# A change to a kernel

A Trainium2 kernel in Tile for eight cores. Each change is traced through the code before it is run; then its result is given, and at the end why.

## The inputs

From the reference program:

~~~python
D_MODEL = 1024
BATCH = 1
SEQ = 1024
DEPTH = 1
CHUNK = 64
Q_BLOCK = 128
PLE_DIM = 256
GLA_HEADS = 4
GLA_DK = D_MODEL // 8
GLA_DV = D_MODEL // 4
GLA_LOWRANK = 16
GLA_TAU = 16.0
SB_HEADS = 8
SB_DH = D_MODEL // 8
GLA_QK = GLA_HEADS * GLA_DK
GLA_V = GLA_HEADS * GLA_DV
SB_W = SB_HEADS * SB_DH
EPS = 1e-6
kernel_name = "hybrid_gla_stickbreak_gated_block"
_drawn_inputs = setup_float32
def setup_float32(seed: int = 0) -> dict:
    key = jax.random.key(0)
    ks = jax.random.split(key, 16)
    d_in = _d_in()
    f32 = jnp.float32
    def nrm(k, shape, fan_in):
        return jax.random.normal(k, shape, f32) * (fan_in ** -0.5)
    def gain(k, shape):
        return 1.0 + 0.05 * jax.random.normal(k, shape, f32)
    return {
        "x": jax.random.normal(ks[0], (BATCH, SEQ, D_MODEL), f32),
        "p": jax.random.normal(ks[1], (DEPTH, BATCH, SEQ, PLE_DIM), f32),
        "g_mix": gain(ks[2], (DEPTH, D_MODEL)),
        "w_in": nrm(ks[3], (DEPTH, D_MODEL, d_in), D_MODEL),
        "w_alpha": nrm(ks[4], (DEPTH, GLA_LOWRANK, GLA_QK), GLA_LOWRANK),
        "b_alpha": 0.5 + 0.1 * jax.random.normal(ks[5], (DEPTH, GLA_QK), f32),
        "g_gla_out": gain(ks[6], (DEPTH, GLA_HEADS, GLA_DV)),
        "w_out_gla": nrm(ks[7], (DEPTH, GLA_V, D_MODEL), GLA_V),
        "w_out_sb": nrm(ks[8], (DEPTH, SB_W, D_MODEL), SB_W),
        "w_out": nrm(ks[9], (DEPTH, D_MODEL, D_MODEL), D_MODEL),
        "g_ple": gain(ks[10], (DEPTH, D_MODEL)),
        "w_ple_gate": nrm(ks[11], (DEPTH, D_MODEL, D_MODEL), D_MODEL),
        "w_ple": nrm(ks[12], (DEPTH, PLE_DIM, D_MODEL), PLE_DIM),
        "g_final": gain(ks[13], (D_MODEL,)),
    }
def setup_float32(seed=0):
    import zlib
    import numpy as np
    out = dict(_drawn_inputs(seed))
    spreads = {}
    factors = {'b_alpha': 4.586, 'g_gla_out': 3.976, 'g_ple': 20.903}
    for name, (base, spread) in spreads.items():
        noise = np.random.default_rng([zlib.crc32(name.encode()), seed]).standard_normal(out[name].shape)
        drawn = base * np.exp(spread * noise) if base else spread * noise
        out[name] = __import__('jax').numpy.asarray(drawn.astype(out[name].dtype))
    for name, factor in factors.items():
        out[name] = (out[name] * factor).astype(out[name].dtype)
    return out
def setup_inputs():
    return {k: jnp.asarray(v).astype(jnp.bfloat16) for k, v in setup_float32(0).items()}
~~~

## The kernel

This version passes the check below. Parts that the changes do not touch are left out, as marked.

~~~python
import numpy as np
import concourse.bass as bass
import concourse.tile as tile
from concourse import libnrt, mybir
from concourse.masks import make_identity
from concourse.kernels.custom_comms.mesh import (
    tile_mesh_allgather_device,
    tile_mesh_alltoall_device,
)
BF = mybir.dt.bfloat16
F16 = mybir.dt.float16
F32 = mybir.dt.float32
ACTF = mybir.ActivationFunctionType
ALU = mybir.AluOpType
GROUPS = [list(range(8))]
EPS = 1e-6
CLAMP = 40.0
OFF_QA, OFF_KA, OFF_VA, OFF_LR, OFF_GA = 0, 512, 1024, 2048, 2064
OFF_QB, OFF_KB, OFF_VB, OFF_GB, OFF_M = 3088, 4112, 5136, 6160, 7184
def input_shard_spec():
    pair = ("core_a", "core_b")
    return {
        "w_alpha": (None, None, pair),
        "b_alpha": (None, pair),
        "g_gla_out": (None, pair, None),
    }
def kernel(tc, ins, outs):
# ... lines 28 to 37 left out
    with ExitStack() as st:
        cp = st.enter_context(tc.sbuf_pool(name="const", bufs=1))
        wp = st.enter_context(tc.sbuf_pool(name="wts", bufs=1))
        big = st.enter_context(tc.sbuf_pool(name="big", bufs=1))
        KB = 1024
        RX, RM, RH, RW, RT = 0, 16 * KB, 48 * KB, 64 * KB, 86 * KB
        RB = 94 * KB
        sp = st.enter_context(tc.sbuf_pool(name="sp", bufs=1))
        sb = st.enter_context(tc.sbuf_pool(name="sb", bufs=3))
        pacc = st.enter_context(tc.psum_pool(name="pacc", bufs=3))
        pz = st.enter_context(tc.psum_pool(name="pz", bufs=4))
        po = st.enter_context(tc.psum_pool(name="po", bufs=1))
        xt = []
        def xload(i):
            t = big.tile([128, 1024], BF, name=f"xt{i}", offset=RX + i * 2 * KB)
            nc.sync.dma_start(out=t[:], in_=x_d[i * 128:(i + 1) * 128, :])
            xt.append(t)
        wnext = [RW]
        def wload(off, n, name):
            t = big.tile([128, 8, n], BF, name=name, offset=wnext[0])
            wnext[0] += 16 * n
            nc.sync.dma_start(out=t[:], in_=w_in[:, :, bass.ds(off, n)])
            return t
        pm = cp.tile([8, 128], BF, name="pm")
        prow = cp.tile([11, 128], BF, name="prow")
# ... lines 63 to 67 left out
        wgb = wload(OFF_GB + pid * 128, 128, "wgb")
        wkb = wload(OFF_KB + pid * 128, 128, "wkb")
# ... lines 70 to 73 left out
        wqb = wload(OFF_QB + pid * 128, 128, "wqb")
        wga = wload(OFF_GA + head * 256, 256, "wga")
        wvb = wload(OFF_VB + pid * 128, 128, "wvb")
        wlr = wp.tile([128, 8, 16], BF, name="wlr")
        nc.sync.dma_start(out=wlr[:], in_=w_in[:, :, OFF_LR:OFF_LR + 16])
        wal = wp.tile([16, 128], BF, name="wal")
# ... lines 80 to 86 left out
        x_own = sp.tile([128, 1024], BF, name="x_own")
        p_own = sp.tile([128, 256], BF, name="p_own")
# ... lines 89 to 91 left out
        flag_t = nc.inline_tensor(np.tile(np.array([[0.0], [1.0]], np.float32), (4, 128)).reshape(8, 128), name="flagtab")
        flag = cp.tile([128, 1], F32, name="flag")
        nc.sync.dma_start(out=flag[:], in_=flag_t[bass.ds(pid, 1), :].rearrange("o p -> p o"))
        wm = big.tile([128, 8, 2048], BF, name="wm", offset=RM)
        nc.sync.dma_start(out=wm[:], in_=w_in[:, :, OFF_M:OFF_M + 2048])
        def wfull(key, name, k=8, off=None):
            t = wp.tile([128, k, 1024], BF, name=name) if off is None else big.tile([128, k, 1024], BF, name=name, offset=off)
            nc.sync.dma_start(out=t[:], in_=ins[key][0].rearrange("(k p) c -> p k c", p=128))
            return t
        wpl = wfull("w_ple", "wpl", 2)
        wos = wfull("w_out_sb", "wos")
        gfin = cp.tile([128, 1024], BF, name="gfin")
        nc.sync.dma_start(out=gfin[:], in_=ins["g_final"][:].unsqueeze(0).to_broadcast([128, 1024]))
        ident = cp.tile([128, 128], BF, name="ident")
        make_identity(nc, ident[:])
        mhalf = cp.tile([128, 1], F32, name="mhalf")
        nc.gpsimd.memset(mhalf[:], -0.5)
        identf = cp.tile([128, 128], F32, name="identf")
        nc.gpsimd.tensor_copy(out=identf[:], in_=ident[:])
        onesm = cp.tile([128, 128], F32, name="onesm")
        nc.gpsimd.memset(onesm[:], 1.0)
        nc.scalar.preload_act_table_set("sigmoid_and_others")
        def rows_to_cols(rows, n, name):
            pt = pz.tile([128, 8, 128], BF, name="pt", tag="z")
            nc.tensor.transpose(pt[:, 0, 0:(n + 1) // 2 * 2][:, 0:n], rows[:], ident[0:n, 0:n])
            c = cp.tile([128, n], F32, name=name)
            nc.vector.tensor_copy(out=c[:], in_=pt[:, 0, 0:n])
            return c
        NOSYNC = mybir.DependencyInfo(mybir.DependencyClass.NoSync, mybir.DependencyReason.DATA)
        def after(inst, *prev):
            for q in prev:
                tc.add_manual_dep(inst.ins, q.ins.name, NOSYNC, reason="activation table order")
            return inst
        sig_insts, exp_insts, pre = [], [], []
        def act_el(**kw):
            i = after(nc.scalar.activation(**kw), pre[0])
            exp_insts.append(i)
            return i
        def rms_rs(src, name, n=1024):
            junk = sb.tile([128, 1024], BF, name="junk", bufs=1)
            ss = sb.tile([128, 1], F32, name="ss", bufs=4)
            nc.scalar.activation(out=junk[:], in_=src, func=ACTF.Square, accum_out=ss[:])
            rs = sb.tile([128, 1], F32, name="rs", bufs=4)
            nc.gpsimd.tensor_scalar(out=rs[:], in0=ss[:], scalar1=1.0 / n, scalar2=EPS, op0=ALU.mult, op1=ALU.add)
            nc.gpsimd.tensor_tensor(out=rs[:], in0=rs[:], in1=mhalf[:], op=ALU.pow)
            return rs
        def transpose_to(dst, src, gain):
            pt = pz.tile([128, 8, 128], BF, name="pt", tag="z")
            for k in range(8):
                nc.tensor.transpose(pt[:, k, :], src[:, k * 128:(k + 1) * 128], ident[:])
            if gain is None:
                nc.vector.tensor_copy(out=dst, in_=pt[:])
            else:
                nc.vector.tensor_tensor(out=dst, in0=pt[:], in1=gain.unsqueeze(2).to_broadcast([128, 8, 128]), op=ALU.mult)
        hT = big.tile([128, 8, 1024], BF, name="hT", offset=RH)
        hTo = sp.tile([128, 8, 128], BF, name="hTo")
        def norm_tile(src, dst):
            rs = rms_rs(src[:], "x")
            xn = big.tile([128, 1024], BF, name="xn", offset=RW + 4 * KB)
            nc.vector.tensor_scalar(out=xn[:], in0=src[:], scalar1=rs[:], scalar2=None, op0=ALU.mult)
            transpose_to(dst, xn, gm)
        ssx = cp.tile([128, 8], F32, name="ssx")
        rsn = cp.tile([128, 8], F32, name="rsn")
        rsB = sp.tile([128, 1024], F32, name="rsB")
        def raw_tile(i):
            transpose_to(hT[:, :, i * 128:(i + 1) * 128], xt[i], gm)
            junk = sb.tile([128, 1024], BF, name="junk", bufs=1)
            nc.scalar.activation(out=junk[:], in_=xt[i][:], func=ACTF.Square, accum_out=ssx[:, i:i + 1])
        def rs_half(hf):
            sl = slice(hf * 4, hf * 4 + 4)
            nc.gpsimd.tensor_scalar(out=rsn[:, sl], in0=ssx[:, sl], scalar1=1.0 / 1024, scalar2=EPS, op0=ALU.mult, op1=ALU.add)
            nc.gpsimd.tensor_tensor(out=rsn[:, sl], in0=rsn[:, sl], in1=mhalf[:].to_broadcast([128, 4]), op=ALU.pow)
            dg = sb.tile([128, 4, 128], F32, name="dg", tag="zc", bufs=4)
            nc.gpsimd.tensor_tensor(out=dg[:], in0=identf[:].unsqueeze(1).to_broadcast([128, 4, 128]),
                                    in1=rsn[:, sl].unsqueeze(2).to_broadcast([128, 4, 128]), op=ALU.mult)
            ps = pacc.tile([128, 512], F32, name="acc")
            nc.tensor.matmul(ps[:], lhsT=onesm[:], rhs=dg[:].rearrange("p a b -> p (a b)"), start=True, stop=True)
            nc.vector.tensor_copy(out=rsB[:, hf * 512:(hf + 1) * 512], in_=ps[:])
        def projT(w, col, m, src, lo, n=512):
            ps = pacc.tile([128, 512], F32, name="acc")
            for k in range(8):
                nc.tensor.matmul(ps[:m, :n], lhsT=w[:, k, col:col + m], rhs=src[:, k, lo:lo + n],
                                 start=(k == 0), stop=(k == 7))
            return ps
        xoff = [RX]
        def xtmp(name):
            t = big.tile([128, 512], F32, name=name, offset=xoff[0])
            xoff[0] += 2 * KB
            return t
        def silu_from(ps, rsb, gain, name):
            g = xtmp(name + "_g")
            nc.vector.tensor_tensor(out=g[:], in0=ps, in1=rsb, op=ALU.mult)
            e = xtmp(name + "_e")
            sig_insts.append(nc.scalar.activation(out=e[:], in_=g[:], func=ACTF.Sigmoid))
            r = sp.tile([128, 512], BF, name=name)
            if gain is None:
                nc.gpsimd.tensor_tensor(out=r[:], in0=g[:], in1=e[:], op=ALU.mult)
            else:
                nc.vector.scalar_tensor_tensor(out=r[:], in0=g[:], scalar=gain, in1=e[:], op0=ALU.mult, op1=ALU.mult)
            return r
        scale = 128.0 ** -0.5
        sgb, sga = [], []
        qTb = sp.tile([128, 1024], BF, name="qTb")
        kTb = sp.tile([128, 1024], BF, name="kTb")
        def sb_gate(hf):
            sl = slice(hf * 512, (hf + 1) * 512)
            ps = projT(wgb, 0, 128, hT, hf * 512)
            sgb.append(silu_from(ps[:], rsB[:, sl], None, f"sgb{hf}"))
        def sb_k(hf):
            sl = slice(hf * 512, (hf + 1) * 512)
            ps = projT(wkb, 0, 128, hT, hf * 512)
            nc.vector.tensor_tensor(out=kTb[:, sl], in0=ps[:], in1=rsB[:, sl], op=ALU.mult)
        def sb_q(hf):
            sl = slice(hf * 512, (hf + 1) * 512)
            ps = projT(wqb, 0, 128, hT, hf * 512)
            nc.vector.scalar_tensor_tensor(out=qTb[:, sl], in0=ps[:], scalar=scale, in1=rsB[:, sl], op0=ALU.mult, op1=ALU.mult)
        gm = rows_to_cols(pm, 8, "gm")
        for i in range(4):
            raw_tile(i)
        rs_half(0)
        sb_gate(0)
        sb_k(0)
        for i in range(4, 8):
            raw_tile(i)
        rs_half(1)
        sb_q(0)
        sb_gate(1)
        ntri = cp.tile([128, 128], F16, name="ntri")
# ... lines 220 to 222 left out
        nones = cp.tile([128, 128], F16, name="nones")
        nc.gpsimd.memset(nones[:], -1.0)
        ones = cp.tile([128, 128], BF, name="ones")
        nc.gpsimd.memset(ones[:], 1.0)
        m01 = cp.tile([128, 128], F16, name="m01")
# ... lines 228 to 230 left out
        mneg = cp.tile([128, 128], BF, name="mneg")
# ... lines 232 to 234 left out
        mpast = cp.tile([128, 4, 128], mybir.dt.int8, name="mpast")
        mfut = cp.tile([128, 4, 128], mybir.dt.int8, name="mfut")
        tm = sb.tile([128, 4, 128], BF, name="tm", tag="q2", bufs=2)
# ... lines 238 to 242 left out
        tm2 = sb.tile([128, 4, 128], BF, name="tm2", tag="q2", bufs=2)
# ... lines 244 to 248 left out
        rmask = cp.tile([128, 8, 64], F32, name="rmask")
        nc.gpsimd.memset(rmask[:], 1.0)
        nc.gpsimd.memset(rmask[:, :, 0:1], 0.0)
        epsb = cp.tile([128, 1], F32, name="epsb")
        nc.gpsimd.memset(epsb[:], EPS)
        oneb = cp.tile([128, 1], F32, name="oneb")
        nc.gpsimd.memset(oneb[:], 1.0)
        pcol = rows_to_cols(prow, 11, "pcol")
        gple, bal, gg = pcol[:, 0:8], pcol[:, 8:9], pcol[:, 9:11]
        hTh = big.tile([128, 8, 512], BF, name="hTh", offset=RT)
        nc.vector.tensor_copy(out=hTh[:], in_=hT[:, :, bass.ds((vpid % 2) * 512, 512)])
        rsBh = sp.tile([128, 512], F32, name="rsBh")
        nc.vector.tensor_copy(out=rsBh[:], in_=rsB[:, bass.ds((vpid % 2) * 512, 512)])
        rsnh = cp.tile([128, 4], F32, name="rsnh")
        nc.vector.tensor_copy(out=rsnh[:], in_=rsn[:, bass.ds((vpid % 2) * 4, 4)])
        for b in range(2):
            ps = projT(wga, b * 128, 128, hTh, 0)
            sga.append(silu_from(ps[:], rsBh[:], gg[:, b:b + 1], f"sga{b}"))
        pre.append(after(nc.scalar.preload_act_table_set("natural_log_exp_and_others"), *sig_insts))
        sb_k(1)
        sb_q(1)
        vb = sp.tile([128, 8, 128], BF, name="vb")
        def sb_v(b2):
            ps = pacc.tile([128, 512], F32, name="acc")
            for bb in range(4):
                b = b2 * 4 + bb
                for k in range(8):
                    nc.tensor.matmul(ps[:, bb * 128:(bb + 1) * 128], lhsT=hT[:, k, b * 128:(b + 1) * 128],
                                     rhs=wvb[:, k, :], start=(k == 0 and bb == 0), stop=(k == 7), skip_group_check=True)
            nc.vector.tensor_tensor(out=vb[:, b2 * 4:b2 * 4 + 4, :], in0=ps[:].rearrange("p (a b) -> p a b", b=128),
                                    in1=rsn[:, b2 * 4:b2 * 4 + 4].unsqueeze(2).to_broadcast([128, 4, 128]), op=ALU.mult)
        sendB = sp.tile([128, 8, 128], BF, name="sendB")
        sendA = sp.tile([128, 8, 128], BF, name="sendA")
        def sb_attend(g):
            oT = po.tile([128, 512], F32, name="oT")
            lacc = sb.tile([128, 512], F16, name="lacc", tag="lacc", bufs=2)
            nc.gpsimd.memset(lacc[:], 0.0)
            jmax = 4 * g + 3
            for j in range(jmax, -1, -1):
                t0 = max(512 * g, 128 * j)
                n = 512 * (g + 1) - t0
                o0 = t0 - 512 * g
                diag = 128 * j >= 512 * g
                z = pz.tile([128, 512], F32, name="z", tag="z")
                kj = kTb[:, j * 128:(j + 1) * 128]
                nc.tensor.matmul(z[:, :n], lhsT=kj, rhs=qTb[:, t0:t0 + n], start=True, stop=True, skip_group_check=True)
                zc = sb.tile([128, 512], F32, name="zc", tag="zc", bufs=4)
                nc.vector.tensor_scalar(out=zc[:, :n], in0=z[:, :n], scalar1=CLAMP, scalar2=None, op0=ALU.min)
                act_el(out=zc[:, :n], in_=zc[:, :n], func=ACTF.Exp)
                act_el(out=zc[:, :n], in_=zc[:, :n], func=ACTF.Ln, bias=oneb[:])
                L = sb.tile([128, 512], F16, name="L", tag="L", bufs=3)
                nc.vector.tensor_tensor(out=L[:, :n], in0=zc[:, :n], in1=z[:, :n], op=ALU.max)
                if diag:
                    nc.vector.tensor_tensor(out=L[:, 0:128], in0=L[:, 0:128], in1=m01[:], op=ALU.mult)
                    nc.tensor.matmul(z[:, 0:128], lhsT=ident[:], rhs=mneg[:], start=False, stop=True, skip_group_check=True)
                nc.tensor.matmul(z[:, :n], lhsT=ntri[:], rhs=L[:, :n], start=False, stop=True, skip_group_check=True)
                if j < jmax:
                    nc.tensor.matmul(z[:, :n], lhsT=nones[:], rhs=lacc[:, o0:o0 + n], start=False, stop=True, skip_group_check=True)
                w = sb.tile([128, 512], BF, name="w", tag="w", bufs=2)
                act_el(out=w[:, :n], in_=z[:, :n], func=ACTF.Exp)
                if j > 0:
                    nc.gpsimd.tensor_tensor(out=lacc[:, o0:o0 + n], in0=lacc[:, o0:o0 + n], in1=L[:, :n], op=ALU.add)
                nc.tensor.matmul(oT[:, o0:o0 + n], lhsT=vb[:, j, :], rhs=w[:, :n], start=(j == jmax), stop=(j == 0),
                                 skip_group_check=True)
            s = sgb[g]
            nc.vector.tensor_tensor(out=sendB[:, :, g * 64:64 + g * 64], in0=oT[:].rearrange("p (s t) -> p s t", t=64),
                                    in1=s[:].rearrange("p (s t) -> p s t", t=64), op=ALU.mult)
        sm = big.tile([128, 4, 512], BF, name="sm", offset=RW + 8 * KB)
        def m_proj(q):
            ps = pacc.tile([128, 512], F32, name="acc")
            for k in range(8):
                nc.tensor.matmul(ps[:], lhsT=hTo[:, k, :], rhs=wm[:, k, q * 512:(q + 1) * 512], start=(k == 0), stop=(k == 7))
            nc.vector.tensor_copy(out=sm[:, q, :], in_=ps[:])
        sb_v(0)
        sb_attend(0)
        def softplus_neg(u, bias):
            xoff[0] = RX
            ny = xtmp("ny")
            nc.vector.tensor_scalar(out=ny[:], in0=u, scalar1=-1.0, scalar2=bias, op0=ALU.mult, op1=ALU.add)
            zc = xtmp("nzc")
            nc.vector.tensor_scalar(out=zc[:], in0=ny[:], scalar1=CLAMP, scalar2=None, op0=ALU.min)
            act_el(out=zc[:], in_=zc[:], func=ACTF.Exp)
            act_el(out=zc[:], in_=zc[:], func=ACTF.Ln, bias=oneb[:])
            spt = xtmp("spt")
            nc.vector.tensor_tensor(out=spt[:], in0=zc[:], in1=ny[:], op=ALU.max)
            return spt
        nbal = cp.tile([128, 1], F32, name="nbal")
        nc.gpsimd.tensor_scalar(out=nbal[:], in0=bal, scalar1=-1.0, scalar2=None, op0=ALU.mult)
        ps = projT(wlr, 0, 16, hTh, 0)
        lrT = big.tile([16, 512], BF, name="lrT", offset=RX + 14 * KB)
        nc.vector.tensor_tensor(out=lrT[:], in0=ps[:16, :], in1=rsBh[:16, :], op=ALU.mult)
        ups = pacc.tile([128, 512], F32, name="acc")
        nc.tensor.matmul(ups[:], lhsT=wal[:], rhs=lrT[:], start=True, stop=True)
        spt = softplus_neg(ups[:], nbal[:])
        cs = big.tile([128, 8, 64], F32, name="cs", offset=RX + 8 * KB)
# ... lines 344 to 346 left out
        eb = sp.tile([128, 8, 64], F32, name="eb")
        enb = sp.tile([128, 8, 64], F32, name="enb")
# ... lines 349 to 352 left out
        ctot = cp.tile([128, 8], F32, name="ctot")
        nc.vector.tensor_copy(out=ctot[:], in_=cs[:, :, 63])
        cinc = cp.tile([128, 9], F32, name="cinc")
        nc.vector.memset(cinc[:, 0:1], 0.0)
        onesf = cp.tile([128, 8], F32, name="onesf")
# ... lines 358 to 360 left out
        dpre = cp.tile([128, 8], F32, name="dpre")
        act_el(out=dpre[:], in_=cinc[:, 0:8], func=ACTF.Exp, scale=-1.0 / 16)
        ebr = big.tile([128, 512], F32, name="ebr", offset=RX + 10 * KB)
        enbr = big.tile([128, 512], F32, name="enbr", offset=RX + 12 * KB)
# ... lines 365 to 367 left out
        kd = sp.tile([128, 512], BF, name="kd")
        ki = sp.tile([128, 512], BF, name="ki")
        nc.vector.tensor_tensor(out=kd[:], in0=kps[:], in1=enbr[:], op=ALU.mult)
        nc.vector.tensor_tensor(out=ki[:], in0=kps[:], in1=ebr[:], op=ALU.mult)
        ke = sp.tile([128, 8, 64], BF, name="ke")
# ... lines 373 to 375 left out
        keT = sp.tile([128, 2, 4, 128], BF, name="keT")
        nc.gpsimd.memset(keT[:], 0.0)
        ptk = pz.tile([128, 8, 128], BF, name="pt", tag="z")
        for b in range(4):
            nc.tensor.transpose(ptk[:, b, :], ke2[:, b * 128:(b + 1) * 128], ident[:])
        for cc in range(2):
            nc.vector.tensor_copy(out=keT[cc * 64:(cc + 1) * 64, cc], in_=ptk[cc * 64:(cc + 1) * 64, 0:4, :])
        sb_v(1)
        va = sp.tile([128, 4, 256], BF, name="va")
        for b2 in range(2):
            ps = pacc.tile([128, 512], F32, name="acc")
# ... lines 387 to 395 left out
        Sb = sp.tile([128, 9, 256], BF, name="Sb")
        for c2 in range(4):
            kv = pacc.tile([128, 512], F32, name="acc")
# ... lines 399 to 401 left out
            for cc in range(2):
                n = c2 * 2 + cc
                Sn = sb.tile([128, 256], F32, name="Sn", bufs=2)
                if n == 0:
                    nc.vector.tensor_copy(out=Sn[:], in_=kv[:, 0:256])
                else:
                    nc.vector.scalar_tensor_tensor(out=Sn[:], in0=Sf[0][:], scalar=eb[:, n, 63:64],
                                                   in1=kv[:, cc * 256:(cc + 1) * 256], op0=ALU.mult, op1=ALU.add)
                nc.gpsimd.tensor_copy(out=Sb[:, n + 1, :], in_=Sn[:])
                Sf[0] = Sn
        st_all = sp.tile([128, 8, 256], BF, name="st_all")
        st_mine = sp.tile([128, 256], BF, name="st_mine")
        nc.gpsimd.tensor_copy(out=st_mine[:], in_=Sb[:, 8, :])
        tile_mesh_allgather_device(tc, st_all[:], st_mine[:], "R p f -> S p R f", replica_groups=GROUPS)
        sb_attend(1)
        recvB = big.tile([128, 8, 128], BF, name="recvB", offset=RB)
        tile_mesh_alltoall_device(tc, recvB[:], sendB[:], replica_groups=GROUPS)
        qps = projT(wqa, 0, 128, hTh, 0)
        qd = sp.tile([128, 512], BF, name="qd")
        qi = sp.tile([128, 512], BF, name="qi")
        qD = sp.tile([128, 8, 64], BF, name="qD")
        nc.vector.scalar_tensor_tensor(out=qd[:], in0=qps[:], scalar=scale, in1=ebr[:], op0=ALU.mult, op1=ALU.mult)
        nc.vector.scalar_tensor_tensor(out=qi[:], in0=qps[:], scalar=scale, in1=enbr[:], op0=ALU.mult, op1=ALU.mult)
        nc.vector.tensor_tensor(out=qD[:], in0=qd[:].rearrange("p (a b) -> p a b", b=64),
                                in1=dpre[:].unsqueeze(2).to_broadcast([128, 8, 64]), op=ALU.mult)
        attn = sp.tile([128, 4, 128], BF, name="attn")
        nc.gpsimd.memset(attn[:], 0.0)
        for (kk, qq, mm) in ((kd, qd, mpast), (ki, qi, mfut)):
            pp = pacc.tile([128, 512], F32, name="acc")
            for b in range(4):
                nc.tensor.matmul(pp[:, b * 128:(b + 1) * 128], lhsT=kk[:, b * 128:(b + 1) * 128],
                                 rhs=qq[:, b * 128:(b + 1) * 128], start=True, stop=True, skip_group_check=True)
            nc.vector.copy_predicated(out=attn[:].rearrange("p a b -> p (a b)"),
                                      mask=mm[:].rearrange("p a b -> p (a b)"), data=pp[:])
        norm_tile(x_own, hTo[:])
        m_proj(2)
        m_proj(3)
        s8 = sp.tile([128, 256], BF, name="s8")
        nc.vector.tensor_scalar(out=s8[:].unsqueeze(1), in0=st_all[:, bass.ds((vpid // 2) * 2, 1), :], scalar1=flag[:], scalar2=None, op0=ALU.mult)
        ops = []
        sq = []
        for b in range(2):
            o = pacc.tile([128, 512], F32, name="acc")
            for blk in range(4):
                nc.tensor.matmul(o[:, blk * 128:(blk + 1) * 128], lhsT=va[:, blk, b * 128:(b + 1) * 128],
                                 rhs=attn[:, blk, :], start=(blk == 0), stop=False, skip_group_check=True)
            for n in range(1, 8):
                nc.tensor.matmul(o[:, n * 64:(n + 1) * 64], lhsT=Sb[:, n, b * 128:(b + 1) * 128],
# ... lines 450 to 452 left out
            q2 = sb.tile([128, 512], BF, name="q2", bufs=2)
            nc.scalar.activation(out=q2[:], in_=o[:], func=ACTF.Square)
            of = sb.tile([128, 512], F32, name="of", tag="t32", bufs=3)
# ... lines 456 to 458 left out
        ssp = pacc.tile([128, 512], F32, name="acc")
        for b in range(2):
            nc.tensor.matmul(ssp[:], lhsT=ones[:], rhs=sq[b][:], start=(b == 0), stop=(b == 1))
        rsg = sb.tile([128, 512], F32, name="rsg", tag="t32", bufs=3)
# ... lines 463 to 467 left out
        recvA = big.tile([128, 8, 128], BF, name="recvA", offset=RB + 2 * KB)
# ... lines 469 to 471 left out
        pT = sp.tile([128, 2, 128], BF, name="pT")
        pt = pz.tile([128, 8, 128], BF, name="pt", tag="z")
# ... lines 474 to 476 left out
        ple = big.tile([128, 1024], BF, name="ple", offset=RW + 20 * KB)
        for hf in range(2):
            ps = pacc.tile([128, 512], F32, name="acc")
            for k in range(2):
                nc.tensor.matmul(ps[:], lhsT=pT[:, k, :], rhs=wpl[:, k, hf * 512:(hf + 1) * 512], start=(k == 0), stop=(k == 1))
            nc.vector.tensor_copy(out=ple[:, hf * 512:(hf + 1) * 512], in_=ps[:])
        wo = wfull("w_out", "wo", off=RH)
        wog = wfull("w_out_gla", "wog", off=RX)
        wpg = wfull("w_ple_gate", "wpg", off=RM)
        rA = big.tile([128, 4, 2, 2, 64], BF, name="rA", offset=RT)
        for a in range(2):
            nc.vector.tensor_copy(out=rA[:, :, :, a, :],
                                  in_=recvA[:].rearrange("p (h a) f -> p h a f", a=2)[:, :, a, :].rearrange("p h (b t) -> p h b t", b=2))
        for q in (2, 3, 0, 1):
            after(nc.scalar.activation(out=sm[:, q, :], in_=sm[:, q, :], func=ACTF.Sigmoid), *exp_insts)
        mg = big.tile([128, 1024], BF, name="mg", offset=RW + 12 * KB)
        mgT = big.tile([128, 8, 128], BF, name="mgT", offset=RW + 14 * KB)
        uT = big.tile([128, 8, 128], BF, name="uT", offset=RW + 18 * KB)
        t2s = []
        for hf in range(2):
            sl = slice(hf * 512, (hf + 1) * 512)
            pb = pacc.tile([128, 512], F32, name="acc")
            for k in range(8):
                nc.tensor.matmul(pb[:], lhsT=recvB[:, k, :], rhs=wos[:, k, sl], start=(k == 0), stop=(k == 7))
            t2 = big.tile([128, 512], F32, name=f"t2{hf}", offset=RW + (4 + 2 * hf) * KB)
            nc.vector.tensor_tensor(out=t2[:], in0=pb[:], in1=sm[:, 2 + hf, :], op=ALU.mult)
            t2s.append(t2)
        qs = [slice(q * 256, (q + 1) * 256) for q in range(4)]
        def banks():
            return [pz.tile([128, 512], F32, name="z", tag="z") for _ in range(2)]
        def quarter(ps, q):
            return ps[q // 2][:, (q % 2) * 256:(q % 2) * 256 + 256]
        def mm(ps, q, ks, lhs, w, fresh):
            for k in ks:
                nc.tensor.matmul(quarter(ps, q), lhsT=lhs(k), rhs=w[:, k, qs[q]],
                                 start=(fresh and k == 0 and q % 2 == 0), stop=(k == 7), skip_group_check=True)
        def transpose_q(dst, src, q, gain):
            pt = pacc.tile([128, 2, 128], BF, name="ptq", tag="acc")
            for k in range(2):
                nc.tensor.transpose(pt[:, k, :], src[:, (q * 2 + k) * 128:(q * 2 + k + 1) * 128], ident[:])
            if gain is None:
                nc.scalar.copy(out=dst[:, q * 2:q * 2 + 2, :], in_=pt[:])
            else:
                nc.vector.tensor_tensor(out=dst[:, q * 2:q * 2 + 2, :], in0=pt[:],
                                        in1=gain[:, q * 2:q * 2 + 2].unsqueeze(2).to_broadcast([128, 2, 128]), op=ALU.mult)
        def chained(ps, srcT, src, w, gain, fresh, done):
            L = lambda k: srcT[:, k, :]
            for q in range(4):
                mm(ps, q, (0, 1), L, w, fresh)
            transpose_q(srcT, src, 2, gain)
            for q in range(4):
                mm(ps, q, (2, 3), L, w, fresh)
            transpose_q(srcT, src, 3, gain)
            for q in range(2):
                mm(ps, q, (4, 5), L, w, fresh)
            for q in range(2):
                mm(ps, q, (6, 7), L, w, fresh)
                done(q)
            for q in range(2, 4):
                mm(ps, q, (4, 5, 6, 7), L, w, fresh)
                done(q)
        x1 = banks()
        for hf in range(2):
            nc.tensor.matmul(x1[hf][:], lhsT=ident[:], rhs=x_own[:, hf * 512:(hf + 1) * 512], start=True, stop=False,
                             skip_group_check=True)
        xb = big.tile([128, 1024], BF, name="xb", offset=RW + 16 * KB)
        x2 = big.tile([128, 1024], F32, name="x2", offset=RW + 4 * KB)
        x2g = big.tile([128, 1024], F32, name="x2g", offset=RW)
        yo = big.tile([128, 1024], BF, name="yo", offset=RT + 6 * KB)
        s1 = cp.tile([128, 5], F32, name="s1")
        nc.gpsimd.memset(s1[:, 4:5], EPS)
        s2 = cp.tile([128, 5], F32, name="s2")
        nc.gpsimd.memset(s2[:, 4:5], EPS)
        def sumsq(src, acc):
            junk = sb.tile([128, 1024], BF, name="junk", bufs=1)
            nc.scalar.activation(out=junk[:, 0:256], in_=src, func=ACTF.Square, scale=1.0 / 32, accum_out=acc)
        def rsqrt4(parts, name):
            t = cp.tile([128, 1], F32, name=name)
            nc.vector.tensor_reduce(out=t[:], in_=parts[:], op=ALU.add, axis=mybir.AxisListType.X)
            nc.gpsimd.tensor_tensor(out=t[:], in0=t[:], in1=mhalf[:], op=ALU.pow)
            return t
        def x1_done(q):
            nc.vector.tensor_copy(out=xb[:, qs[q]], in_=quarter(x1, q))
            sumsq(quarter(x1, q), s1[:, q:q + 1])
            if q >= 2:
                transpose_q(uT, xb, q - 2, gple)
        with tc.manual_schedule(engines={mybir.EngineType.PE}):
            pa = banks()
            for q in range(4):
                mm(pa, q, range(8), lambda k: rA[:, k // 2, k % 2, :, :].rearrange("p a t -> p (a t)"), wog, True)
                c = slice((q % 2) * 256, (q % 2) * 256 + 256)
                t1 = sb.tile([128, 256], F32, name="t1", tag="qt", bufs=3)
                nc.vector.tensor_tensor(out=t1[:], in0=quarter(pa, q), in1=sm[:, q // 2, c], op=ALU.mult)
                nc.vector.tensor_tensor(out=mg[:, qs[q]], in0=t1[:], in1=t2s[q // 2][:, c], op=ALU.add)
                if q >= 2:
                    transpose_q(mgT, mg, q - 2, None)
            chained(x1, mgT, mg, wo, None, False, x1_done)
            pg = banks()
            rs1 = rsqrt4(s1, "rs1")
            def gate_done(q):
                e = sb.tile([128, 256], F32, name="e", tag="qt", bufs=3)
                nc.scalar.activation(out=e[:], in_=quarter(pg, q), func=ACTF.Sigmoid, scale=rs1[:])
                nc.vector.tensor_tensor(out=e[:], in0=e[:], in1=ple[:, qs[q]], op=ALU.mult)
                nc.vector.tensor_tensor(out=x2[:, qs[q]], in0=e[:], in1=quarter(x1, q), op=ALU.add)
                sumsq(x2[:, qs[q]], s2[:, q:q + 1])
                eng = nc.vector if q == 3 else nc.gpsimd
                eng.tensor_tensor(out=x2g[:, qs[q]], in0=x2[:, qs[q]], in1=gfin[:, qs[q]], op=ALU.mult)
            chained(pg, uT, xb, wpg, gple, True, gate_done)
        rs2 = rsqrt4(s2, "rs2")
        nc.vector.tensor_scalar(out=yo[:, 0:512], in0=x2g[:, 0:512], scalar1=rs2[:], scalar2=None, op0=ALU.mult)
        nc.scalar.mul(out=yo[:, 512:1024], in_=x2g[:, 512:1024], mul=rs2[:])
        yall = big.tile([128, 8, 1024], BF, name="yall", offset=RM + 16 * KB)
        o4 = out[0].rearrange("(a r j) d -> a j r d", a=2, j=64)
        with tc.collective(replica_groups=GROUPS, shared_outs=[yall[:]], sems=2) as cc:
            for arm in tc.SwitchCoreId([mybir.EngineType.Pool], n=128):
                r = arm.logical % 8
                node0 = arm.logical - r
                phys = [libnrt.logical_to_physical_core_id(node0 + q, arm.node_id_4) for q in range(8)]
                if r == 0:
                    cc.wait_entry_barrier(synchronizes=[])
                    for hf in range(2):
                        tot = sum(bin(libnrt.get_dma_mask_from_physical(phys[q], phys[0])).count("1") for q in range(1, 8))
                        cc.wait_inc(cc.sems[hf], tot, acquire=[yall[:, :, hf * 512:(hf + 1) * 512]])
                else:
                    pa = libnrt.PhysicalAddress.from_phys(phys[0])
                    mask = libnrt.get_dma_mask_from_physical(phys[r], phys[0])
                    for hf in range(2):
                        cc.remote_dma(yall[:, r, hf * 512:(hf + 1) * 512], yo[:, hf * 512:(hf + 1) * 512], remote_sem=cc.sems[hf],
                                      pid=pa.pnc, routing_id=pa.rid, dma_engine_mask=mask)
        for arm in tc.SwitchCoreId([mybir.EngineType.SP], n=128):
            if arm.logical % 8 == 0:
                for a in range(2):
                    nc.sync.dma_start(out=o4[a][:, 0, :], in_=yo[a * 64:(a + 1) * 64, :])
                for hf in range(2):
                    for a in range(2):
                        nc.sync.dma_start(out=o4[a][:, 1:8, hf * 512:(hf + 1) * 512],
                                          in_=yall[a * 64:(a + 1) * 64, 1:8, hf * 512:(hf + 1) * 512])
~~~

## The check

Each version is built for the chip and then run in the instruction-level simulator with its race detector on. The run must end, and the outputs must be finite and agree with the reference within bounds. A version can fail by a data race, a semaphore race, a deadlock, NaN or inf, wrong values, a read of memory that it has not written, or a refusal by the build. The simulator fills memory that was never written with NaN and refuses most reads of bytes that still belong to an earlier tile. Tile gives a tile its slot at its first write; tiles of one tag take their slots in the order in which the code first writes them, while other ready work may be reordered; a deadlock over slots is found when the kernel is built.

## Change 1, to the kernel above

~~~diff
--- before.py
+++ after.py
@@ -104,12 +104,10 @@
         nc.sync.dma_start(out=gfin[:], in_=ins["g_final"][:].unsqueeze(0).to_broadcast([128, 1024]))
         ident = cp.tile([128, 128], BF, name="ident")
         make_identity(nc, ident[:])
+        ones = cp.tile([128, 128], BF, name="ones")
+        nc.gpsimd.memset(ones[:], 1.0)
         mhalf = cp.tile([128, 1], F32, name="mhalf")
         nc.gpsimd.memset(mhalf[:], -0.5)
-        identf = cp.tile([128, 128], F32, name="identf")
-        nc.gpsimd.tensor_copy(out=identf[:], in_=ident[:])
-        onesm = cp.tile([128, 128], F32, name="onesm")
-        nc.gpsimd.memset(onesm[:], 1.0)
         nc.scalar.preload_act_table_set("sigmoid_and_others")
         def rows_to_cols(rows, n, name):
             pt = pz.tile([128, 8, 128], BF, name="pt", tag="z")
@@ -154,18 +152,38 @@
         rsn = cp.tile([128, 8], F32, name="rsn")
         rsB = sp.tile([128, 1024], F32, name="rsB")
         def raw_tile(i):
-            transpose_to(hT[:, :, i * 128:(i + 1) * 128], xt[i], gm)
-            junk = sb.tile([128, 1024], BF, name="junk", bufs=1)
-            nc.scalar.activation(out=junk[:], in_=xt[i][:], func=ACTF.Square, accum_out=ssx[:, i:i + 1])
+            dst = hT[:, :, i * 128:(i + 1) * 128]
+            pt = pz.tile([128, 8, 128], BF, name="pt", tag="z")
+            for k in range(8):
+                nc.tensor.transpose(pt[:, k, :], xt[i][:, k * 128:(k + 1) * 128], ident[:])
+            if i % 2:
+                for k in range(8):
+                    nc.scalar.activation(out=dst[:, k, :], in_=pt[:, k, :], func=ACTF.Copy, scale=gm[:, k:k + 1])
+            else:
+                nc.vector.tensor_tensor(out=dst, in0=pt[:], in1=gm[:].unsqueeze(2).to_broadcast([128, 8, 128]), op=ALU.mult)
+        def sumsq_tile(i):
+            if i % 2:
+                junk = sb.tile([128, 1024], BF, name="junkv", tag="dgh", bufs=1)
+                nc.vector.tensor_tensor_reduce(out=junk[:], in0=xt[i][:], in1=xt[i][:], scale=1.0, scalar=0.0, op0=ALU.mult,
+                                               op1=ALU.add, accum_out=ssx[:, i:i + 1])
+            else:
+                junk = sb.tile([128, 1024], BF, name="junk", bufs=1)
+                nc.scalar.activation(out=junk[:], in_=xt[i][:], func=ACTF.Square, accum_out=ssx[:, i:i + 1])
         def rs_half(hf):
             sl = slice(hf * 4, hf * 4 + 4)
             nc.gpsimd.tensor_scalar(out=rsn[:, sl], in0=ssx[:, sl], scalar1=1.0 / 1024, scalar2=EPS, op0=ALU.mult, op1=ALU.add)
             nc.gpsimd.tensor_tensor(out=rsn[:, sl], in0=rsn[:, sl], in1=mhalf[:].to_broadcast([128, 4]), op=ALU.pow)
-            dg = sb.tile([128, 4, 128], F32, name="dg", tag="zc", bufs=4)
-            nc.gpsimd.tensor_tensor(out=dg[:], in0=identf[:].unsqueeze(1).to_broadcast([128, 4, 128]),
-                                    in1=rsn[:, sl].unsqueeze(2).to_broadcast([128, 4, 128]), op=ALU.mult)
+            rhi = cp.tile([128, 4], BF, name=f"rhi{hf}")
+            nc.gpsimd.tensor_copy(out=rhi[:], in_=rsn[:, sl])
+            rlo = cp.tile([128, 4], BF, name=f"rlo{hf}")
+            nc.gpsimd.tensor_tensor(out=rlo[:], in0=rsn[:, sl], in1=rhi[:], op=ALU.subtract)
+            dg = sb.tile([128, 2, 4, 128], BF, name="dg", tag="dgh", bufs=1)
+            for part, r, eng in ((0, rhi, nc.vector), (1, rlo, nc.gpsimd)):
+                eng.tensor_tensor(out=dg[:, part], in0=ident[:].unsqueeze(1).to_broadcast([128, 4, 128]),
+                                  in1=r[:].unsqueeze(2).to_broadcast([128, 4, 128]), op=ALU.mult)
             ps = pacc.tile([128, 512], F32, name="acc")
-            nc.tensor.matmul(ps[:], lhsT=onesm[:], rhs=dg[:].rearrange("p a b -> p (a b)"), start=True, stop=True)
+            for part in range(2):
+                nc.tensor.matmul(ps[:], lhsT=ones[:], rhs=dg[:, part].rearrange("p a b -> p (a b)"), start=(part == 0), stop=(part == 1))
             nc.vector.tensor_copy(out=rsB[:, hf * 512:(hf + 1) * 512], in_=ps[:])
         def projT(w, col, m, src, lo, n=512):
             ps = pacc.tile([128, 512], F32, name="acc")
@@ -193,37 +211,38 @@
         sgb, sga = [], []
         qTb = sp.tile([128, 1024], BF, name="qTb")
         kTb = sp.tile([128, 1024], BF, name="kTb")
-        def sb_gate(hf):
+        def sb_gate(hf, ps):
+            sgb.append(silu_from(ps[:], rsB[:, hf * 512:(hf + 1) * 512], None, f"sgb{hf}"))
+        def sb_k(hf, ps):
             sl = slice(hf * 512, (hf + 1) * 512)
-            ps = projT(wgb, 0, 128, hT, hf * 512)
-            sgb.append(silu_from(ps[:], rsB[:, sl], None, f"sgb{hf}"))
-        def sb_k(hf):
+            nc.vector.tensor_tensor(out=kTb[:, sl], in0=ps[:], in1=rsB[:, sl], op=ALU.mult)
+        def sb_q(hf, ps):
             sl = slice(hf * 512, (hf + 1) * 512)
-            ps = projT(wkb, 0, 128, hT, hf * 512)
-            nc.vector.tensor_tensor(out=kTb[:, sl], in0=ps[:], in1=rsB[:, sl], op=ALU.mult)
-        def sb_q(hf):
-            sl = slice(hf * 512, (hf + 1) * 512)
-            ps = projT(wqb, 0, 128, hT, hf * 512)
             nc.vector.scalar_tensor_tensor(out=qTb[:, sl], in0=ps[:], scalar=scale, in1=rsB[:, sl], op0=ALU.mult, op1=ALU.mult)
         gm = rows_to_cols(pm, 8, "gm")
         for i in range(4):
             raw_tile(i)
+        ps_g = projT(wgb, 0, 128, hT, 0)
+        ps_k = projT(wkb, 0, 128, hT, 0)
+        for i in range(4):
+            sumsq_tile(i)
         rs_half(0)
-        sb_gate(0)
-        sb_k(0)
+        sb_gate(0, ps_g)
+        sb_k(0, ps_k)
         for i in range(4, 8):
             raw_tile(i)
+        for i in range(4, 8):
+            sumsq_tile(i)
+        sb_q(0, projT(wqb, 0, 128, hT, 0))
+        ps_g = projT(wgb, 0, 128, hT, 512)
         rs_half(1)
-        sb_q(0)
-        sb_gate(1)
+        sb_gate(1, ps_g)
         ntri = cp.tile([128, 128], F16, name="ntri")
         nc.gpsimd.memset(ntri[:], -1.0)
         nc.gpsimd.affine_select(out=ntri[:], in_=ntri[:], compare_op=ALU.is_ge, fill=0.0, base=0,
                                 pattern=[[-1, 128]], channel_multiplier=1)
         nones = cp.tile([128, 128], F16, name="nones")
         nc.gpsimd.memset(nones[:], -1.0)
-        ones = cp.tile([128, 128], BF, name="ones")
-        nc.gpsimd.memset(ones[:], 1.0)
         m01 = cp.tile([128, 128], F16, name="m01")
         nc.gpsimd.memset(m01[:], 1.0)
         nc.gpsimd.affine_select(out=m01[:], in_=m01[:], compare_op=ALU.is_gt, fill=0.0, base=0,
@@ -246,7 +265,7 @@
                                 pattern=[[0, 4], [-1, 128]], channel_multiplier=1)
         nc.gpsimd.memset(tm2[64:128, :, 0:64], 0.0)
         nc.gpsimd.tensor_copy(out=mfut[:], in_=tm2[:])
-        rmask = cp.tile([128, 8, 64], F32, name="rmask")
+        rmask = cp.tile([128, 8, 64], BF, name="rmask")
         nc.gpsimd.memset(rmask[:], 1.0)
         nc.gpsimd.memset(rmask[:, :, 0:1], 0.0)
         epsb = cp.tile([128, 1], F32, name="epsb")
@@ -265,8 +284,8 @@
             ps = projT(wga, b * 128, 128, hTh, 0)
             sga.append(silu_from(ps[:], rsBh[:], gg[:, b:b + 1], f"sga{b}"))
         pre.append(after(nc.scalar.preload_act_table_set("natural_log_exp_and_others"), *sig_insts))
-        sb_k(1)
-        sb_q(1)
+        sb_k(1, projT(wkb, 0, 128, hT, 512))
+        sb_q(1, projT(wqb, 0, 128, hT, 512))
         vb = sp.tile([128, 8, 128], BF, name="vb")
         def sb_v(b2):
             ps = pacc.tile([128, 512], F32, name="acc")
@@ -319,6 +338,7 @@
             for k in range(8):
                 nc.tensor.matmul(ps[:], lhsT=hTo[:, k, :], rhs=wm[:, k, q * 512:(q + 1) * 512], start=(k == 0), stop=(k == 7))
             nc.vector.tensor_copy(out=sm[:, q, :], in_=ps[:])
+        norm_tile(x_own, hTo[:])
         sb_v(0)
         sb_attend(0)
         def softplus_neg(u, bias):
@@ -413,9 +433,6 @@
         st_mine = sp.tile([128, 256], BF, name="st_mine")
         nc.gpsimd.tensor_copy(out=st_mine[:], in_=Sb[:, 8, :])
         tile_mesh_allgather_device(tc, st_all[:], st_mine[:], "R p f -> S p R f", replica_groups=GROUPS)
-        sb_attend(1)
-        recvB = big.tile([128, 8, 128], BF, name="recvB", offset=RB)
-        tile_mesh_alltoall_device(tc, recvB[:], sendB[:], replica_groups=GROUPS)
         qps = projT(wqa, 0, 128, hTh, 0)
         qd = sp.tile([128, 512], BF, name="qd")
         qi = sp.tile([128, 512], BF, name="qi")
@@ -433,7 +450,9 @@
                                  rhs=qq[:, b * 128:(b + 1) * 128], start=True, stop=True, skip_group_check=True)
             nc.vector.copy_predicated(out=attn[:].rearrange("p a b -> p (a b)"),
                                       mask=mm[:].rearrange("p a b -> p (a b)"), data=pp[:])
-        norm_tile(x_own, hTo[:])
+        sb_attend(1)
+        recvB = big.tile([128, 8, 128], BF, name="recvB", offset=RB)
+        tile_mesh_alltoall_device(tc, recvB[:], sendB[:], replica_groups=GROUPS)
         m_proj(2)
         m_proj(3)
         s8 = sp.tile([128, 256], BF, name="s8")
@@ -485,7 +504,7 @@
         wpg = wfull("w_ple_gate", "wpg", off=RM)
         rA = big.tile([128, 4, 2, 2, 64], BF, name="rA", offset=RT)
         for a in range(2):
-            nc.vector.tensor_copy(out=rA[:, :, :, a, :],
+            nc.gpsimd.tensor_copy(out=rA[:, :, :, a, :],
                                   in_=recvA[:].rearrange("p (h a) f -> p h a f", a=2)[:, :, a, :].rearrange("p h (b t) -> p h b t", b=2))
         for q in (2, 3, 0, 1):
             after(nc.scalar.activation(out=sm[:, q, :], in_=sm[:, q, :], func=ACTF.Sigmoid), *exp_insts)
@@ -505,11 +524,11 @@
         def banks():
             return [pz.tile([128, 512], F32, name="z", tag="z") for _ in range(2)]
         def quarter(ps, q):
-            return ps[q // 2][:, (q % 2) * 256:(q % 2) * 256 + 256]
+            return ps[q % 2][:, (q // 2) * 256:(q // 2) * 256 + 256]
         def mm(ps, q, ks, lhs, w, fresh):
             for k in ks:
                 nc.tensor.matmul(quarter(ps, q), lhsT=lhs(k), rhs=w[:, k, qs[q]],
-                                 start=(fresh and k == 0 and q % 2 == 0), stop=(k == 7), skip_group_check=True)
+                                 start=(fresh and k == 0 and q < 2), stop=(k == 7), skip_group_check=True)
         def transpose_q(dst, src, q, gain):
             pt = pacc.tile([128, 2, 128], BF, name="ptq", tag="acc")
             for k in range(2):
@@ -527,24 +546,26 @@
             for q in range(4):
                 mm(ps, q, (2, 3), L, w, fresh)
             transpose_q(srcT, src, 3, gain)
-            for q in range(2):
-                mm(ps, q, (4, 5), L, w, fresh)
-            for q in range(2):
-                mm(ps, q, (6, 7), L, w, fresh)
-                done(q)
-            for q in range(2, 4):
-                mm(ps, q, (4, 5, 6, 7), L, w, fresh)
-                done(q)
+            mm(ps, 0, (4, 5), L, w, fresh)
+            mm(ps, 2, (4, 5), L, w, fresh)
+            mm(ps, 0, (6, 7), L, w, fresh)
+            done(0)
+            mm(ps, 1, (4, 5, 6, 7), L, w, fresh)
+            done(1)
+            mm(ps, 2, (6, 7), L, w, fresh)
+            done(2)
+            mm(ps, 3, (4, 5, 6, 7), L, w, fresh)
+            done(3)
         x1 = banks()
         for hf in range(2):
-            nc.tensor.matmul(x1[hf][:], lhsT=ident[:], rhs=x_own[:, hf * 512:(hf + 1) * 512], start=True, stop=False,
-                             skip_group_check=True)
+            for q in (hf, hf + 2):
+                nc.tensor.matmul(quarter(x1, q), lhsT=ident[:], rhs=x_own[:, qs[q]], start=(q < 2), stop=False, skip_group_check=True)
         xb = big.tile([128, 1024], BF, name="xb", offset=RW + 16 * KB)
         x2 = big.tile([128, 1024], F32, name="x2", offset=RW + 4 * KB)
         x2g = big.tile([128, 1024], F32, name="x2g", offset=RW)
         yo = big.tile([128, 1024], BF, name="yo", offset=RT + 6 * KB)
-        s1 = cp.tile([128, 5], F32, name="s1")
-        nc.gpsimd.memset(s1[:, 4:5], EPS)
+        s1 = cp.tile([128, 3], F32, name="s1")
+        nc.gpsimd.memset(s1[:, 2:3], EPS)
         s2 = cp.tile([128, 5], F32, name="s2")
         nc.gpsimd.memset(s2[:, 4:5], EPS)
         def sumsq(src, acc):
@@ -557,7 +578,10 @@
             return t
         def x1_done(q):
             nc.vector.tensor_copy(out=xb[:, qs[q]], in_=quarter(x1, q))
-            sumsq(quarter(x1, q), s1[:, q:q + 1])
+            if q == 3:
+                for b in range(2):
+                    junk = sb.tile([128, 1024], BF, name="junk", bufs=1)
+                    nc.scalar.activation(out=junk[:, 0:512], in_=x1[b][:], func=ACTF.Square, scale=1.0 / 32, accum_out=s1[:, b:b + 1])
             if q >= 2:
                 transpose_q(uT, xb, q - 2, gple)
         with tc.manual_schedule(engines={mybir.EngineType.PE}):
@@ -583,31 +607,32 @@
                 eng.tensor_tensor(out=x2g[:, qs[q]], in0=x2[:, qs[q]], in1=gfin[:, qs[q]], op=ALU.mult)
             chained(pg, uT, xb, wpg, gple, True, gate_done)
         rs2 = rsqrt4(s2, "rs2")
-        nc.vector.tensor_scalar(out=yo[:, 0:512], in0=x2g[:, 0:512], scalar1=rs2[:], scalar2=None, op0=ALU.mult)
-        nc.scalar.mul(out=yo[:, 512:1024], in_=x2g[:, 512:1024], mul=rs2[:])
+        for q in (0, 2):
+            nc.vector.tensor_scalar(out=yo[:, qs[q]], in0=x2g[:, qs[q]], scalar1=rs2[:], scalar2=None, op0=ALU.mult)
+            nc.scalar.mul(out=yo[:, qs[q + 1]], in_=x2g[:, qs[q + 1]], mul=rs2[:])
         yall = big.tile([128, 8, 1024], BF, name="yall", offset=RM + 16 * KB)
         o4 = out[0].rearrange("(a r j) d -> a j r d", a=2, j=64)
-        with tc.collective(replica_groups=GROUPS, shared_outs=[yall[:]], sems=2) as cc:
+        with tc.collective(replica_groups=GROUPS, shared_outs=[yall[:]], sems=4) as cc:
             for arm in tc.SwitchCoreId([mybir.EngineType.Pool], n=128):
                 r = arm.logical % 8
                 node0 = arm.logical - r
                 phys = [libnrt.logical_to_physical_core_id(node0 + q, arm.node_id_4) for q in range(8)]
                 if r == 0:
                     cc.wait_entry_barrier(synchronizes=[])
-                    for hf in range(2):
-                        tot = sum(bin(libnrt.get_dma_mask_from_physical(phys[q], phys[0])).count("1") for q in range(1, 8))
-                        cc.wait_inc(cc.sems[hf], tot, acquire=[yall[:, :, hf * 512:(hf + 1) * 512]])
+                    for q in range(4):
+                        tot = sum(bin(libnrt.get_dma_mask_from_physical(phys[c], phys[0])).count("1") for c in range(1, 8))
+                        cc.wait_inc(cc.sems[q], tot, acquire=[yall[:, :, q * 256:(q + 1) * 256]])
                 else:
                     pa = libnrt.PhysicalAddress.from_phys(phys[0])
                     mask = libnrt.get_dma_mask_from_physical(phys[r], phys[0])
-                    for hf in range(2):
-                        cc.remote_dma(yall[:, r, hf * 512:(hf + 1) * 512], yo[:, hf * 512:(hf + 1) * 512], remote_sem=cc.sems[hf],
+                    for q in range(4):
+                        cc.remote_dma(yall[:, r, q * 256:(q + 1) * 256], yo[:, q * 256:(q + 1) * 256], remote_sem=cc.sems[q],
                                       pid=pa.pnc, routing_id=pa.rid, dma_engine_mask=mask)
         for arm in tc.SwitchCoreId([mybir.EngineType.SP], n=128):
             if arm.logical % 8 == 0:
                 for a in range(2):
                     nc.sync.dma_start(out=o4[a][:, 0, :], in_=yo[a * 64:(a + 1) * 64, :])
-                for hf in range(2):
+                for q in range(4):
                     for a in range(2):
-                        nc.sync.dma_start(out=o4[a][:, 1:8, hf * 512:(hf + 1) * 512],
-                                          in_=yall[a * 64:(a + 1) * 64, 1:8, hf * 512:(hf + 1) * 512])
+                        nc.sync.dma_start(out=o4[a][:, 1:8, q * 256:(q + 1) * 256],
+                                          in_=yall[a * 64:(a + 1) * 64, 1:8, q * 256:(q + 1) * 256])
~~~

### Trace

1. Hunks in order.
 - Constants: `ones` moves up; `identf` and `onesm` go.
 - `raw_tile`: its own transposes (tag z), evacuated by ScalarE for odd i and VectorE for even i. `sumsq_tile` is new (tags junk and dgh).
 - `rs_half`: `rhi`, `rlo`, and a bf16 `dg` under tag dgh (bufs=1), feeding two matmuls.
 - `sb_gate`, `sb_k`, `sb_q` take a `ps`; the call order changes (tag acc, 3 banks).
 - `rmask` becomes bf16.
 - `norm_tile(x_own, hTo[:])` moves before `sb_v(0)`; `sb_attend(1)` and the recvB all-to-all move after `attn`.
 - The `rA` copies go to gpsimd.
 - `quarter` maps q to bank q%2, half q//2; start flags, `chained` order, x1 seeds and `s1` follow it.
 - `yo` is written by quarters; the final collective has 4 semaphores.

2. Names. `ones` is memset before its first new read in `rs_half`, and `ssp` still reads it later. The printed readers of `identf` and `onesm` were all in `rs_half`, which no longer names them. `gm` is bound before the first `raw_tile` call, so the closure finds it.

3. `raw_tile(1)`: eight `nc.scalar.activation(... func=ACTF.Copy, scale=gm[:, k:k + 1])` read bf16 from PSUM and write SBUF. `gm` is F32 [128, 8], so the scale is a per-partition [128,1] operand, which the Trainium skill's ScalarE page permits. Copy is among the cheap functions it places in every table set. Shapes are [128,128] on both sides. Tag z has four banks, and each `pt` is freed by its own evacuation.

4. `tensor_tensor_reduce`: both inputs are `xt[i]`, SBUF, same start partition; `junkv` is bf16, but the sum goes to F32 `ssx[:, i:i + 1]`. Could this be low-precision accumulation? The accumulator is F32; only the discarded product is bf16. Columns 0 and 2 come from ScalarE, 1 and 3 from VectorE, so all four are written before `rsn[:, 0:4]` reads them. Whether the builder accepts these arguments is not shown by the printed lines.

5. Tag dgh, one slot: junkv(1), junkv(3), dg(0), junkv(5), junkv(7), dg(1). Both kinds are 2048 B. junkv(5) must outwait dg(0), whose readers are the two `ps` matmuls; these need an acc bank and both halves of `dg`. Neither depends on tiles 4 to 7, so no cycle forms.

6. Tag acc, three banks: ps_g, ps_k, then `ps` of `rs_half(0)` takes the third. The reader of ps_g needs rsB, which needs only that third bank. This is exactly three, and it works. Next, the sb_q(0) projection takes the fourth turn, ps_g the fifth and `rs_half(1)` the sixth. The holders before it are freed by the rsB copy, sb_gate(0), sb_k(0) and sb_q(0), all using half 0 of rsB. At the sixth only the second ps_g need be live. No deadlock.

7. `rs_half` numbers: rhi is the bf16 rounding and rlo the bf16 remainder, so rhi+rlo holds about 16 bits or more. `ident` times either is exact in bf16, and the matmuls accumulate in F32: start on part 0, stop on part 1. The names `rhi{hf}` and `rlo{hf}` keep the halves apart.

8. The `xt` bytes: does silu scratch overwrite them early? `xtmp` places sgb0_g at RX (xt0) and sgb0_e at RX+2K (xt1). Both tiles' readers, transpose and sumsq, are now before `sb_gate(0)`. sgb1 takes xt2 and xt3. The sga pairs take xt4 to xt7, after `sumsq_tile(7)`.

9. Earlier `norm_tile`: `xn` lies at RW+4K to RW+6K. wgb ends at RW+2K and wkb at RW+4K, so with no load in the omitted lines 70 to 73 that region is wqb. Its last reader, `projT(wqb, 0, 128, hT, 512)`, stands just before the moved call. If an omitted `wload` put a later-read weight there, the slot order could fail; those lines are left out. `sm` begins at RW+8K and is still written only by `m_proj`, later. `hTo` is its own sp tile, and `ss` and `rs` have four slots. The transpose takes a z bank with no earlier holder that needs it.

10. Moved `sb_attend(1)`: it uses po, z, `vb`, `qTb`, `kTb` and `sgb[1]`, all written earlier. `sb_v(1)` precedes it. `sendB` columns 64 to 127 are filled before the all-to-all. The printed collective order stays allgather, then recvB. The attn loop touches only acc banks and its own tiles.

11. `rmask` in bf16 holds exactly 0 and 1; its readers are in omitted lines. `rA` on gpsimd reads `recvA` and writes `rA`, both SBUF, shape [128,4,2,64] each side; PSUM is not involved.

12. Space: dgh adds 2048 B and four small tiles about 128 B after padding. `identf` and `onesm` return 1024 B, `rmask` 1024 B. The net is about +128 B. The total cannot be formed, since omitted lines allocate too.

13. `quarter`: the seeds run q=0 (bank 0, start), q=2 (bank 0, no start), q=1 (bank 1, start), q=3. The Trainium skill's PSUM page says a first matmul clears bits over the whole bank and a later one without the flag overwrites where bits are clear. So q=2 must follow q=0. Both are TensorE writes to one bank of one tile, for which Tile keeps queue order, and MATMULs complete in program order. In `pa`, q=0 starts bank 0, and q=2 opens half 1 without start, leaving q=0's data intact. In `chained(pg...)`, q=0 and q=1 start at k=0 before q=2 and q=3 do.

14. Could a PE write meet a reader in the same bank? In `pa`, VectorE reads quarter 0 (bank 0) while q=1 fills bank 1; q=2 then returns to bank 0. Tile serializes a same-bank pair of two engines, so q=2 waits for that read. In `chained`, done(0) reads bank 0, then `mm(ps, 2, (6, 7)...)` waits likewise. The awaited reads depend on no later PE instruction: gate_done(0) needs pg, rs1, ple and x1, all ready. No cycle with the fixed PE order.

15. Coverage of k: q=0 gets 01, 23, 45, 67; q=2 gets 01, 23, 45, 67; q=1 and q=3 get 4 to 7 at once. Each done follows k=7. The transposes of sources 2 and 3 precede k=4.

16. `s1`: at q=3 both whole banks are squared. All four quarters are finished by then, since `done(2)` came earlier. `s1` columns 0 and 1 come from the two accumulators and column 2 is EPS; scale 1/32 squared gives 1/1024. The reduce over three columns matches mean plus EPS. Quarters permute columns across banks, but a sum ignores order.

17. Tail: VectorE writes qs[0] and qs[2], ScalarE qs[1] and qs[3], so all 1024 columns exist. Senders issue four DMAs of 256 columns, each on `cc.sems[q]`; core 0 waits the sum of the seven masks on the same index and acquires the same slice. The comprehension now uses `c`. Each semaphore counts only its own quarter. Stores read 1:8 by the same four slices.

18. Weighing: no printed line yields a certain fault. The remaining doubts are the omitted weight offsets under `xn`, the unseen space total, and acceptance of `tensor_tensor_reduce`. The riskiest new access is q=2's flagless write beside q=0 in a shared bank; it is closed by `start=(fresh and k == 0 and q < 2)` with q=0 issued first. The forecast is that the version should pass.

Verdict before the run: it passes the check (chance of passing: 77 in 100).

### Result

The version passed the check.

## Why change 1 passed

A near version read memory that it had not written, or went out of bounds:

~~~text
concourse.bass_interp.WorkerFailure: Worker process crashed during simulation: 1 (exit code 1), 2 (exit code 1), 3 (exit code 1), 4 (exit code 1), 5 (exit code 1), 6 (exit code 1), 7 (exit code 1), 8 (exit code 1)
Worker 1 raised RuntimeError: Attempt to read data for sbuf tensor rsB_194 (id: 40) accessed memory that's uninitialized
(The other workers' errors are in this exception's `raised`, and on stderr.)
~~~

From that version to this one:

~~~diff
--- before.py
+++ after.py
@@ -212,31 +212,30 @@
         qTb = sp.tile([128, 1024], BF, name="qTb")
         kTb = sp.tile([128, 1024], BF, name="kTb")
-        def sb_gate(hf):
+        def sb_gate(hf, ps):
+            sgb.append(silu_from(ps[:], rsB[:, hf * 512:(hf + 1) * 512], None, f"sgb{hf}"))
+        def sb_k(hf, ps):
             sl = slice(hf * 512, (hf + 1) * 512)
-            ps = projT(wgb, 0, 128, hT, hf * 512)
-            sgb.append(silu_from(ps[:], rsB[:, sl], None, f"sgb{hf}"))
-        def sb_k(hf):
+            nc.vector.tensor_tensor(out=kTb[:, sl], in0=ps[:], in1=rsB[:, sl], op=ALU.mult)
+        def sb_q(hf, ps):
             sl = slice(hf * 512, (hf + 1) * 512)
-            ps = projT(wkb, 0, 128, hT, hf * 512)
-            nc.vector.tensor_tensor(out=kTb[:, sl], in0=ps[:], in1=rsB[:, sl], op=ALU.mult)
-        def sb_q(hf):
-            sl = slice(hf * 512, (hf + 1) * 512)
-            ps = projT(wqb, 0, 128, hT, hf * 512)
             nc.vector.scalar_tensor_tensor(out=qTb[:, sl], in0=ps[:], scalar=scale, in1=rsB[:, sl], op0=ALU.mult, op1=ALU.mult)
         gm = rows_to_cols(pm, 8, "gm")
         for i in range(4):
             raw_tile(i)
+        ps_g = projT(wgb, 0, 128, hT, 0)
+        ps_k = projT(wkb, 0, 128, hT, 0)
         for i in range(4):
             sumsq_tile(i)
         rs_half(0)
-        sb_gate(0)
-        sb_k(0)
+        sb_gate(0, ps_g)
+        sb_k(0, ps_k)
         for i in range(4, 8):
             raw_tile(i)
         for i in range(4, 8):
             sumsq_tile(i)
-        sb_q(0)
-        sb_gate(1)
+        sb_q(0, projT(wqb, 0, 128, hT, 0))
+        ps_g = projT(wgb, 0, 128, hT, 512)
         rs_half(1)
+        sb_gate(1, ps_g)
         ntri = cp.tile([128, 128], F16, name="ntri")
         nc.gpsimd.memset(ntri[:], -1.0)
@@ -286,6 +285,6 @@
             sga.append(silu_from(ps[:], rsBh[:], gg[:, b:b + 1], f"sga{b}"))
         pre.append(after(nc.scalar.preload_act_table_set("natural_log_exp_and_others"), *sig_insts))
-        sb_k(1)
-        sb_q(1)
+        sb_k(1, projT(wkb, 0, 128, hT, 512))
+        sb_q(1, projT(wqb, 0, 128, hT, 512))
         vb = sp.tile([128, 8, 128], BF, name="vb")
         def sb_v(b2):
~~~

The easiest place to break was the order around the second half of `rsB`. `rs_half(1)` is its only printed writer for columns 512 to 1023, through `nc.vector.tensor_copy(out=rsB[:, hf * 512:(hf + 1) * 512], in_=ps[:])`. `sb_gate(1, ...)` reads those columns inside `silu_from`. Here the projection is issued first as `ps_g = projT(wgb, 0, 128, hT, 512)`, then `rs_half(1)`, then `sb_gate(1, ps_g)`, so only the matmuls move ahead of the scale, not its reader.

The near version called `sb_gate(1)` directly before `rs_half(1)`. Tile derives its dependencies from the order in which the code is traced, so a read traced before the only write has nothing to wait for. The message, "sbuf tensor rsB_194 ... uninitialized", names the tensor but not the columns or the reader. By the code's order that reader is the multiply in `silu_from` for `sgb1`: every other printed read of `rsB` follows the write of its half, and the left-out lines stand either before `rsB` is allocated or after `rs_half(1)`.

Splitting projection from scaling also holds PSUM: ps_g, ps_k and the `ps` of `rs_half(0)` use all three `acc` banks. `sb_gate(0, ps_g)` and `sb_k(0, ps_k)` then release two, and the copy to `rsB` the third, which needs no fourth bank.

The deciding rule comes from the code's order and Tile's tracing; the message confirms it.

On a chip. No chip run of this version is shown, and a pass in the simulator leaves that open.

The trace in hindsight. No step that the forecast rests on proved false. Step 9 slips in saying that `sm` is written only by `m_proj`: the in-place Sigmoid activations write it too, but later still, so its conclusion stands. Step 6 came nearest to the deciding place: it counted the `acc` turns correctly and noted that "The reader of ps_g needs rsB". It did not, however, ask whether half 1 of `rsB` is written before `sb_gate(1, ps_g)` reads it, which is the fault of the near version; the trace covered the bank risk but not this one.

Steps 9, 11 and 12 rested partly on left-out lines: weight offsets, readers of `rmask`, and the space total. The pass settles those for this check, along with the doubt in steps 4 and 18 about `tensor_tensor_reduce`. Step 12's +128 bytes recounts correctly: 2048 + 128 - 1024 - 1024.

To carry over. When a projection is split from its scaling so that matmuls can run before the scale is ready, check for each half that the call which reads the scale still comes after the call which writes that half.
